# A change to a kernel

A Trainium2 kernel in Tile. Each change is traced through the code before it is run; then its result is given, and at the end why.

## The inputs

From the reference program:

~~~python
D_MODEL = 1024
BATCH = 1
SEQ = 1024
DEPTH = 2
GRID_W = 64
CTX_LEN = 256
EPS = 1e-6
LRU_WIDTH = D_MODEL
LRU_HEADS = 8
LRU_HEAD_DIM = LRU_WIDTH // LRU_HEADS
LRU_C = 8.0
CONV_W = 4
CONV_LEFT = 2
FNET_WIDTH = D_MODEL
FNET_GROUPS = 4
FNET_GROUP_DIM = FNET_WIDTH // FNET_GROUPS
EVEN_IN = 2 * (LRU_WIDTH + FNET_WIDTH)
EVEN_MIX = LRU_WIDTH + FNET_WIDTH
RET_HEADS = 4
RET_QK_DIM = D_MODEL // RET_HEADS
RET_V_DIM = 2 * D_MODEL // RET_HEADS
RET_QK = RET_HEADS * RET_QK_DIM
RET_MIX = RET_HEADS * RET_V_DIM
ODD_IN = 2 * RET_QK + 2 * RET_MIX
CHUNK = 128
ROPE_THETA = 10000.0
ROPE_FREQS = RET_QK_DIM // 4
kernel_name = 'hybrid_rglru_fourier_retention_prefix_trunk'
_drawn_inputs = setup_inputs
def setup_inputs(seed: int = 0):
    key = jax.random.key(seed)
    ks = jax.random.split(key, 21)
    n_even = (DEPTH + 1) // 2
    n_odd = DEPTH // 2
    f32 = jnp.float32
    def nrm(k, shape, scale):
        return scale * jax.random.normal(k, shape, f32)
    u = jax.random.uniform(ks[16], (n_even, 2, LRU_WIDTH), f32, 0.9, 0.999)
    a = u ** (1.0 / LRU_C)
    base_lg = jnp.log1p(-jnp.exp2(-5.0 - jnp.arange(RET_HEADS, dtype=f32)))
    return {
        'x': nrm(ks[0], (BATCH, SEQ, D_MODEL), 1.0),
        'c': nrm(ks[1], (BATCH, D_MODEL), 1.0),
        'ctx': nrm(ks[2], (BATCH, CTX_LEN, D_MODEL), 1.0),
        'c_ctx': nrm(ks[3], (D_MODEL,), 1.0),
        'mod_w': nrm(ks[4], (DEPTH, D_MODEL, 3 * D_MODEL), D_MODEL ** -0.5),
        'mod_b': nrm(ks[5], (DEPTH, 3 * D_MODEL), 0.01),
        'pre_g': 1.0 + nrm(ks[6], (DEPTH, D_MODEL), 0.02),
        'post_g': 1.0 + nrm(ks[7], (DEPTH, D_MODEL), 0.02),
        'mix_w_in': nrm(ks[8], (n_even, D_MODEL, EVEN_IN), D_MODEL ** -0.5),
        'mix_w_out': nrm(ks[9], (n_even, EVEN_MIX, D_MODEL), EVEN_MIX ** -0.5),
        'conv_w': nrm(ks[10], (n_even, CONV_W, LRU_WIDTH), CONV_W ** -0.5),
        'conv_b': nrm(ks[11], (n_even, LRU_WIDTH), 0.01),
        'lru_wa': nrm(ks[12], (n_even, 2, LRU_HEADS, LRU_HEAD_DIM, LRU_HEAD_DIM), LRU_HEAD_DIM ** -0.5),
        'lru_ba': nrm(ks[13], (n_even, 2, LRU_WIDTH), 0.01),
        'lru_wx': nrm(ks[14], (n_even, 2, LRU_HEADS, LRU_HEAD_DIM, LRU_HEAD_DIM), LRU_HEAD_DIM ** -0.5),
        'lru_bx': nrm(ks[15], (n_even, 2, LRU_WIDTH), 0.01),
        'lru_lam': jnp.log(a) - jnp.log1p(-a),
        'fnet_w': nrm(ks[17], (n_even, FNET_GROUPS, FNET_GROUP_DIM, FNET_GROUP_DIM), FNET_GROUP_DIM ** -0.5),
        'ret_w_in': nrm(ks[18], (n_odd, D_MODEL, ODD_IN), D_MODEL ** -0.5),
        'ret_w_out': nrm(ks[19], (n_odd, RET_MIX, D_MODEL), RET_MIX ** -0.5),
        'ret_log_gamma': base_lg * jnp.exp(nrm(ks[20], (n_odd, 2, RET_HEADS), 0.05)),
    }
def setup_inputs(seed=0):
    import zlib
    import numpy as np
    out = dict(_drawn_inputs(seed))
    spreads = {}
    factors = {'post_g': 2.754, 'conv_b': 4.414, 'lru_ba': 30.412, 'lru_bx': 8.0}
    for name, (base, spread) in spreads.items():
        noise = np.random.default_rng([zlib.crc32(name.encode()), seed]).standard_normal(out[name].shape)
        drawn = base * np.exp(spread * noise) if base else spread * noise
        out[name] = jnp.asarray(drawn.astype(out[name].dtype))
    for name, factor in factors.items():
        out[name] = (out[name] * factor).astype(out[name].dtype)
    return out
~~~

## The kernel

This version passes the check below. Parts that the changes do not touch are left out, as marked.

~~~python
from contextlib import ExitStack
import numpy as np
import concourse.bass as bass
import concourse.tile as tile
from concourse import mybir
F32 = mybir.dt.float32
F32R = mybir.dt.float32r
AF = mybir.ActivationFunctionType
ALU = mybir.AluOpType
AX = mybir.AxisListType
PSUM = bass.MemoryType.PSUM
DRAM = bass.MemoryType.DRAM
P = 128
D = 1024
T = 1024
TC = 256
NT = T + TC
KT = D // P
EPS = 1e-6
H = 4
NCH = T // P
OW0, OW1, OWE, OWF = [120, 140, 120, 150]
SBB = 9
# ... lines 24 to 26 left out
GT = "aux"
# ... lines 28 to 40 left out
SPB = 4
XI = 4
CHUNKS = [(256, 512), (768, 512), (0, 256)]
def build(nc, tc, I, out, dbg=None):
# ... lines 45 to 47 left out
def _build(ctx, nc, tc, I, out, dbg):
    def mm(o, a, b, start, stop):
        nc.tensor.matmul(o, lhsT=a, rhs=b, start=start, stop=stop)
    def low(o, x, h, eng=None):
        hh = h.bitcast(F32)
        if eng is nc.gpsimd:
            nc.gpsimd.tensor_tensor(out=o, in0=x, in1=hh, op=ALU.subtract)
        else:
            nc.vector.tensor_tensor(out=o, in0=x, in1=hh, op=ALU.subtract)
    def split(x, h, l, he="a", le="v"):
        if he == "a":
            nc.scalar.copy(h, x)
        else:
            nc.vector.tensor_copy(h, x)
        low(l, x, h, nc.gpsimd if le == "g" else None)
    def acc3(o, ah, al, bh, bl, start, stop):
        mm(o, ah, bh, start, False)
        mm(o, ah, bl, False, False)
        mm(o, al, bh, False, stop)
    def pool(name, bufs=1, side=None, space=None):
        kw = dict(name=name, bufs=bufs)
        if side:
            kw["side"] = side
        if space:
            kw["space"] = space
        if space is not DRAM:
            kw["reuse_waits"] = "tile"
        return tc.alloc_tile_pool(**kw)
# ... lines 76 to 79 left out
    qk_d = dram.tile([H, P, NCH, 512], F32, name="qk_d")
    qs_d = dram.tile([H, NCH, P, 768], F32, name="qs_d")
    k_d = dram.tile([H, 10, P, 256], F32, name="k_d")
    v_d = dram.tile([H, 10, P, 2, 512], F32, name="v_d")
    g_d = dram.tile([H, P, NCH, 4, P], F32, name="g_d")
    s_d = dram.tile([H, P, 1024], F32, name="s_d")
# ... lines 86 to 110 left out
    def softplus():
# ... lines 112 to 115 left out
        nc.scalar.activation(t[2], t[1], AF.Exp, scale=-1.0)
# ... lines 117 to 129 left out
    def mod_flush():
        while late:
            late.pop(0)()
    def mod_cols(l, parts, f, pl=None):
        a = ps.tile([P, 512], F32, tag="aux", name="mod_a", bufs=4)
# ... lines 135 to 151 left out
        def columns():
            c = ps.tile([P, 512], F32, tag="aux", name="mod_c", bufs=4)
# ... lines 154 to 164 left out
        late.append(columns)
    def rstd_into(r, ss):
        nc.scalar.activation(r, ss, AF.Sqrt, bias=eps_t, scale=1.0 / D)
        nc.vector.reciprocal(r, r)
    def rstd_cols(ss, cn, res, dg, wait=1):
        n = cn // P
        o = ps.tile([P, 512], F32, tag="aux", name="ssb", bufs=4)
        for i in range(n):
            for k, a in enumerate(ss):
                mm(o[:, i:i + 1], a[:, i * P:(i + 1) * P], ones[:, 0:1], k == 0, k == len(ss) - 1)
        r = cp.tile([P, 4], F32, tag="rcol", name="rcol", bufs=2)
        rstd_into(r[:, :n], o[:, :n])
        for i in range(n):
            nc.scalar.activation(dg[:, i * P:(i + 1) * P], ident, AF.Copy, scale=r[:, i:i + 1])
        for _ in range(wait):
            yield
        b = ps.tile([P, 512], F32, tag="aux", name="rbc", bufs=4)
# ... lines 182 to 196 stand in the diff
        raw = wp.tile([P, 8, P], F32, tag="wr", name="wr", bufs=WRB)
        wh = wp.tile([P, 8, P], F32R, tag="wh", name="wh", bufs=2)
        wl = wp.tile([P, 8, P], F32R, tag="wl", name="wl", bufs=2)
        if off:
            with tc.high_priority(offset=off):
                nc.sync.dma_start(raw, src)
                split(raw, wh, wl, le=le)
        else:
            nc.sync.dma_start(raw, src)
# ... lines 206 to 212 stand in the diff
        c0, cn = CHUNKS[ci]
        for f in range(KT):
            nc.sync.dma_start(xr[f][:, c0:c0 + cn], I["cT"][:, f, :] if c0 == 0 else I["xT"][:, f, c0 - TC:c0 - TC + cn])
    def stats(ci):
        c0, cn = CHUNKS[ci]
        o = ps.tile([P, 512], F32, tag="aux", name="ss", bufs=4)
        for f in range(KT):
            sq = sp.tile([P, 512], F32, tag="sq", name="sq", bufs=4)
            nc.scalar.activation(sq[:, :cn], xr[f][:, c0:c0 + cn], AF.Square)
            mm(o[:, :cn], ones, sq[:, :cn], f == 0, f == KT - 1)
        rstd_into(rs[:, c0:c0 + cn], o[:, :cn])
    def normed(f, ci):
        c0, cn = CHUNKS[ci]
        x = xr[f][:, c0:c0 + cn]
        nc.vector.tensor_tensor(out=x, in0=x, in1=rs[:, c0:c0 + cn], op=ALU.mult)
    def make_h(f, ci):
        c0, cn = CHUNKS[ci]
        s = slice(c0, c0 + cn)
        hh, hl = hx[f][ci]
        j = 1 if c0 == 0 else 0
        x = xr[f][:, s]
        nc.scalar.activation(x, x, AF.Identity, bias=sh[:, 0, f, j:j + 1], scale=gs[:, 0, f, j:j + 1])
        split(x, hh, hl, he="a" if ci == 0 else "v", le="v" if ci == 1 else "g")
    for ci in range(3):
# ... lines 237 to 240 left out
    for ci in range(3):
# ... lines 242 to 246 left out
    pre = [(0, ci, ps.tile([P, 512], F32, tag="mm", name="pj", bufs=4)) for ci in range(3)]
    pre.append((1, 0, ps.tile([P, 512], F32, tag="mm", name="pj", bufs=4)))
    for f in range(KT + LAG):
        if f < KT:
            mod_cols(0, (0, 1), f, sp)
        if 0 < f <= KT:
            late.pop(0)()
# ... lines 254 to 259 left out
        if k >= 0:
            for t, ci, o in pre:
                acc3(o[:, :CHUNKS[ci][1]], w2[t][0][:, k, :], w2[t][1][:, k, :], *hx[k][ci], k == 0, k == KT - 1)
    sp.release()
    def first_tile(t):
        wh, wl = w2[t]
        for ci, (c0, cn) in enumerate(CHUNKS):
# ... lines 267 to 269 left out
            else:
                o = ps.tile([P, 512], F32, tag="mm", name="pj", bufs=4)
                for k in range(KT):
                    acc3(o[:, :cn], wh[:, k, :], wl[:, k, :], *hx[k][ci], k == 0, k == KT - 1)
            yield c0, cn, o
    def gemm(wh, wl, xs, chunks, name, kouter=False, tag="mm"):
        os_ = [ps.tile([P, 512], F32, tag="mm", name=name, bufs=4) for _ in chunks] if kouter else None
        if kouter:
            for k in range(KT):
                for o, ci in zip(os_, chunks):
                    acc3(o[:, :CHUNKS[ci][1]], wh[:, k, :], wl[:, k, :], *xs[k][ci], k == 0, k == KT - 1)
        for i, ci in enumerate(chunks):
            c0, cn = CHUNKS[ci]
            if kouter:
                o = os_[i]
            else:
                o = ps.tile([P, 512], F32, tag=tag, name=name, bufs=4)
                for k in range(KT):
                    acc3(o[:, :cn], wh[:, k, :], wl[:, k, :], *xs[k][ci], k == 0, k == KT - 1)
            yield c0, cn, o
    def proj0(n, off, kouter=False, tag="mm"):
        if n in (0, 16):
            yield from first_tile(n // 16)
            return
        wh, wl = wtile(I["win"][n], off)
        yield from gemm(wh, wl, hx, range(3), "pj", kouter, tag)
    lq = pool("lrub", side="right")
    lp = pool("lru", side="right")
# ... lines 298 to 308 left out
    def channel_mats(g):
# ... lines 310 to 313 left out
        pc = ps.tile([P, 2, 256], F32, tag="aux", name="cwp", bufs=4)
# ... lines 315 to 320 left out
        nc.scalar.copy(f_, pc)
        split(f_, h_, l_)
        return f_, h_, l_
    def four_z(n):
# ... lines 325 to 327 left out
        for c0, cn, o in proj0(n, OW0):
            d0 = T + 1 if c0 == 0 else c0 - TC
            nc.scalar.copy(z[:, d0:d0 + cn], o[:, :cn])
# ... lines 331 to 334 left out
        for c0, cn, o in proj0(16 + n, OW1, tag=GT):
# ... lines 336 to 340 left out
    def mod_next():
        mod_flush()
        mod_cols(*rest.pop(0))
    def lru_in(n):
# ... lines 345 to 348 left out
        for c0, cn, o in proj0(n, OW1):
            d0 = c0 + 2 if c0 == 0 else c0 + 4
            nc.scalar.copy(xa[:, d0:d0 + cn], o[:, :cn])
# ... lines 352 to 356 left out
    def lru_conv(n, xa):
# ... lines 358 to 368 left out
        split(z, zh, zl, he="v")
# ... lines 370 to 373 left out
    for n in range(8):
# ... lines 375 to 377 left out
        split(gr, gh, gl, he="v")
# ... lines 379 to 386 left out
        for d in range(2):
            for gi, dst in ((0, r[d]), (1, b[d])):
                for (z0, cn), (c0, _) in zip(ZCH, CHUNKS):
                    o = ps.tile([P, 512], F32, tag="aux", name="pg", bufs=4)
                    acc3(o[:, :cn], gh[:, 2 * d + gi, :], gl[:, 2 * d + gi, :], zh[:, z0:z0 + cn], zl[:, z0:z0 + cn], True, True)
                    intab(nc.scalar.activation(dst[:, c0:c0 + cn], o[:, :cn], AF.Sigmoid, bias=lrub[:, gi, d, n:n + 1], scale=1.0))
# ... lines 393 to 397 left out
        for d in range(2):
            intab(nc.scalar.activation(t[d], r[d], AF.Tanh, scale=sp8[:, d, n:n + 1]))
# ... lines 400 to 422 left out
    def stage(cn):
        return stg.tile([P, 512], F32, tag="st", name="st", bufs=12)[:, :cn]
    def load_raw(src, chunks):
        for k in range(KT):
            raw = {}
            for ci in chunks:
                c0, cn = CHUNKS[ci]
                if c0 == 0:
                    if k % 2 == 0:
                        rc = stage(512)
                        nc.sync.dma_start(rc.rearrange("p (k t) -> p k t", k=2), src[k:k + 2, :, 0:TC].rearrange("k p t -> p k t"))
                    raw[ci] = rc[:, (k % 2) * TC:(k % 2 + 1) * TC]
                else:
                    raw[ci] = stage(512)
                    nc.sync.dma_start(raw[ci], src[k, :, c0:c0 + cn])
            yield raw
    def load_y(raws, xs, le="v"):
        for k, raw in enumerate(raws):
            for ci in raw:
                xs[k][ci] = xtile1(k, ci)
                split(raw[ci], *xs[k][ci], he="v" if ci == 2 else "a", le="v" if ci == 2 else le)
            yield
# ... lines 445 to 449 left out
    COSE, COSO, SINE, SINO = (0, 258), (258, 256), (514, 256), (770, 258)
# ... lines 451 to 457 left out
        for c0, cn, o in proj0(24 + n, OW0, kouter):
            intab(nc.scalar.activation(sgb[:, c0:c0 + cn], o[:, :cn], AF.Silu))
        return sgb
    def dft_tables():
        for j in range(2):
            for b in range(2):
# ... lines 464 to 466 left out
                split(dr, dh[:, j, s], dl[:, j, s], he="v", le="g")
    for g in range(4):
        cf, ch, cl = channel_mats(g) if g else cw0
        zz = []
        for ct in range(2):
# ... lines 472 to 479 left out
            for e, op in ((0, ALU.add), (1, ALU.subtract)):
# ... lines 481 to 487 left out
            zz.append(t)
        zx = [fq.tile([1, 512], F32R, tag=f"zx{p}", name=f"zx{p}") for p in "hl"]
        split(zz[0][1][0:1, :], *zx)
        zcx, zsx = zz[0][2][0:1, :], zz[0][0][0:1, :]
        for i, (a, b) in enumerate(zip(*zz)):
# ... lines 493 to 495 left out
            else:
                nc.vector.tensor_tensor(out=b, in0=a, in1=b, op=ALU.add if i < 3 else ALU.subtract)
# ... lines 498 to 500 left out
        for e in range(2):
            zh = fq.tile([P, 512], F32R, tag=f"zh{e}", name=f"zh{e}")
            zl = fq.tile([P, 512], F32R, tag=f"zl{e}", name=f"zl{e}")
            split(zz[1][1 + 2 * e], zh, zl)
            zf.append((zz[1][2 + 2 * e], zh, zl))
# ... lines 506 to 509 left out
        side = iter(())
        if g == 3:
            sgb[1] = gate_b(7, True)
            mod_flush()
            wp.release()
            lc = pool("l1c", side="right")
            stg = pool("stage", side="right")
            yx = [[None] * 3 for _ in range(KT)]
            side = load_y(load_raw(ya_d, [0, 2]), yx, "g")
        A = {}
        Ac = []
        for e in range(2):
            wc, zh, zl = zf[e]
            for par in range(2):
                pa = ps.tile([P, 2, 256], F32, tag="aux", name="pa", bufs=4)
                for j in range(2):
                    s = slice(par * 256 + j * P, par * 256 + (j + 1) * P)
                    acc3(pa[:, j, :], zh[:, s], zl[:, s], ch[:, e, :], cl[:, e, :], True, e == 1)
                    if e == 0:
                        acc3(pa[:, j, :], zx[0][:, s], zx[1][:, s], ch[0:1, 1, :], cl[0:1, 1, :], False, True)
                ah = fp.tile([P, 2, 256], F32R, tag=f"ah{e}{par}", name="ah")
                al = fp.tile([P, 2, 256], F32R, tag=f"al{e}{par}", name="al")
                split(pa, ah, al)
                A[e, par] = (ah, al)
                next(side, None)
            pa = ps.tile([P, 2, 256], F32, tag="aux", name="pac", bufs=4)
# ... lines 536 to 538 left out
            a = fp.tile([P, 256], F32, tag=f"ac{e}", name="ac")
            nc.scalar.copy(a, pa[:, 0, :])
            Ac.append(a)
        for ct in range(2):
            cs = slice(ct * P, (ct + 1) * P)
            pn = ps.tile([P, 512], F32, tag="aux", name="pn", bufs=4)
# ... lines 545 to 552 left out
            def dftmm(e, par, blk):
                next(side, None)
                o = ps.tile([P, 512], F32, tag="aux", name="pd", bufs=4)
                b0, bn = blk
                ah, al = A[e, par]
                for j in range(2):
                    acc3(o[:, :bn], ah[:, j, cs], al[:, j, cs], dh[:, j, b0:b0 + bn], dl[:, j, b0:b0 + bn], j == 0, j == 1)
                return o
            pe = dftmm(0, 0, COSE)
            po = dftmm(0, 1, COSO)
            spe = fp.tile([P, 258], F32, tag="spe", name="spe")
            nc.scalar.activation(spe[:, 0:258:2], pe[:, 0:258:2], AF.Identity, bias=nb[:, 0:1], scale=1.0)
            nc.scalar.activation(spe[:, 1:258:2], pe[:, 1:258:2], AF.Identity, bias=nb[:, 2:3], scale=1.0)
            u = fp.tile([P, 256], F32, tag="u", name="u")
            nc.vector.tensor_tensor(out=u, in0=spe[:, 0:256], in1=po[:, 0:256], op=ALU.add)
            w = spe[:, 0:256]
            nc.vector.tensor_tensor(out=w, in0=spe[:, 0:256], in1=po[:, 0:256], op=ALU.subtract)
# ... lines 570 to 572 left out
            nc.scalar.copy(sqe, qe[:, 0:256])
# ... lines 574 to 576 left out
            nc.vector.tensor_tensor(out=x, in0=sqe, in1=qo[:, 0:256], op=ALU.subtract)
            y = fp.tile([P, NT], F32, tag="y", name="y", bufs=1)
            L = TC
            nc.vector.tensor_tensor(out=y[:, L:L + 256], in0=u, in1=v, op=ALU.subtract)
            nc.vector.tensor_tensor(out=y[:, L + 1023:L + 768:-1], in0=u[:, 1:], in1=v[:, 1:], op=ALU.add)
            nc.vector.tensor_tensor(out=y[:, L + 512:L + 256:-1], in0=w, in1=x, op=ALU.add)
            nc.vector.tensor_tensor(out=y[:, L + 513:L + 768], in0=w[:, 1:], in1=x[:, 1:], op=ALU.subtract)
            nc.vector.tensor_tensor(out=y[:, L + 256:L + 257], in0=spe[:, 256:257], in1=qo[:, 256:257], op=ALU.subtract)
            nc.vector.tensor_tensor(out=y[:, L + 768:L + 769], in0=spe[:, 256:257], in1=qo[:, 256:257], op=ALU.add)
            pcx = ps.tile([P, 2, 130], F32, tag="aux", name="pcx", bufs=4)
# ... lines 587 to 589 left out
            nc.scalar.activation(spc[:, 0:130:2], pcx[:, 0, 0:130:2], AF.Identity, bias=nb[:, 1:2], scale=1.0)
            nc.scalar.activation(spc[:, 1:130:2], pcx[:, 0, 1:130:2], AF.Identity, bias=nb[:, 3:4], scale=1.0)
            nc.vector.tensor_tensor(out=y[:, 0:129], in0=spc[:, 0:129], in1=pcx[:, 1, 0:129], op=ALU.subtract)
# ... lines 593 to 595 left out
    for _ in side:
# ... lines 597 to 599 left out
    fq.release()
    fp.release()
    fc.release()
    fz.release()
    wa, wb = [pool(f"w1{i}", side="right") for i in "ab"]
    turn = [0, 0]
    def w1tile(src, off, le="g"):
        i = turn[0] % 4
        turn[0] += 1
        raw = (wb if i // 2 else wa).tile([P, 4, 256], F32, tag="wr", name="wr1", bufs=2)
        if i == 3:
            wh, wl = [wb.tile([P, 4, 256], F32R, tag=n, name="w1") for n in ("sx", "sy")]
        else:
            wh, wl = [(wb if i // 2 else wa).tile([P, 4, 256], F32R, tag=n, name="w1", bufs=2 - i // 2) for n in ("wh", "wl")]
        with tc.high_priority(offset=off):
            nc.sync.dma_start(raw, src)
            split(raw, wh, wl, le=le)
        return wh, wl
# ... lines 618 to 624 stand in the diff
        wh, wl = [w.rearrange("p k (j m) -> p (k j) m", j=2) for w in (wh, wl)]
        yield from gemm(wh, wl, xs, chunks, "po", kouter)
    ssum = ep.tile([P, NT], F32, name="ssum")
    mskE = stage(512).rearrange("p (a n) -> p a n", n=P)
    nc.sync.dma_start(mskE, I["mskE"])
    lg = lc.tile([P, 8], F32, name="lg")
    nc.sync.dma_start(lg, I["lg"].partition_broadcast(P))
    kx = lc.tile([P, 8], F32, name="kx")
    nc.sync.dma_start(kx, I["kx"])
    qd = lc.tile([P, H, 2], F32, name="qd")
    kd = lc.tile([P, H, 6], F32, name="kd")
    cdec = lc.tile([P, 8], F32, name="cdec")
    msk = stg.tile([P, H, P], F32, name="msk")
    for d in range(2):
        for h in range(H):
            sc = lg[:, d * H + h:d * H + h + 1]
            nc.scalar.activation(qd[:, h, d:d + 1], kx[:, 6 + d:7 + d], AF.Exp, scale=sc)
            for a, b in ((d, d + 1), (2 + 2 * d, 4 + 2 * d)):
                nc.scalar.activation(kd[:, h, a:b], kx[:, a:b], AF.Exp, scale=sc)
            t = stage(P)
            nc.scalar.activation(t, mskE[:, 2 * d, :], AF.Exp, scale=sc)
# ... lines 646 to 650 left out
    nc.scalar.activation(cdec, lg, AF.Exp, scale=128.0)
    nc.vector.tensor_scalar(out=kd, in0=kd, scalar1=1.0 / 16, scalar2=None, op0=ALU.mult)
    def first_half(chunks):
        for f in range(KT):
            for c0, cn, o in outproj0(f, 0, yx, chunks, f == KT - 1):
                nc.scalar.copy(acc[f][cidx[c0]], o[:, :cn])
            yield
    def second_half(chunks):
        for f in range(KT):
            for c0, cn, o in outproj0(f, 1, yx, chunks):
                s = slice(c0, c0 + cn)
                a = acc[f][cidx[c0]]
# ... lines 663 to 671 left out
            yield
    def load_xi(f, ci, t):
        c0, cn = CHUNKS[ci]
# ... lines 675 to 677 left out
    def boundary(ci):
        c0, cn = CHUNKS[ci]
        s = slice(c0, c0 + cn)
        j = 1 if c0 == 0 else 0
        for f in range(KT):
            hx[f][ci] = xtile1(f, ci)
        res = []
        xi = [load_xi(f, ci, stage(cn)) for f in range(XI)]
        yield from rstd_cols([ssum[:, s]], cn, res, stage(cn), RW[ci])
        r = res[0]
        for f in range(KT):
            x_ = xi.pop(0)
            a = acc[f][ci]
            nc.vector.tensor_tensor(out=a, in0=a, in1=r, op=ALU.mult)
            nc.vector.scalar_tensor_tensor(out=a, in0=a, scalar=gp[:, 0, f, j:j + 1], in1=x_, op0=ALU.mult, op1=ALU.add)
            if f + XI < KT:
                xi.append(load_xi(f + XI, ci, stage(cn)))
# ... lines 695 to 704 left out
            yield
        for _ in range(BW1 if ci == 1 else BW):
            yield
        yield from rstd_cols([ssum[:, s]], cn, res, stage(cn), RW[ci])
        r2 = res[1]
        normed_.add(ci)
        def h1(f):
            a = acc[f][ci]
            nc.vector.tensor_tensor(out=a, in0=a, in1=r2, op=ALU.mult)
            nc.scalar.activation(a, a, AF.Identity, bias=sh[:, 1, f, j:j + 1], scale=gs[:, 1, f, j:j + 1])
            return a
        if ci != 1:
            for f in range(KT):
                split(h1(f), *hx[f][ci], le="g" if ci else "v")
                yield
            return
        for k in range(4):
            a, c = acc[k][0], acc[k + 4][0]
            b, d = h1(k), h1(k + 4)
            comb["d"][k] = hx[k + 4][1]
            comb["t1"][k] = hx[k][1]
            split(d, *hx[k + 4][1])
            yield
            t1 = stage(512)
            nc.vector.tensor_tensor(out=t1, in0=b, in1=a, op=ALU.subtract)
            split(t1, *hx[k][1])
            nc.gpsimd.tensor_tensor(out=b, in0=d, in1=b, op=ALU.subtract)
            yield
            nc.vector.tensor_tensor(out=d, in0=d, in1=t1, op=ALU.subtract)
            nc.vector.tensor_tensor(out=c, in0=c, in1=d, op=ALU.subtract)
            yield
            yield
    def steps(gen, n):
        for _ in range(n):
            if next(gen, 0) == 0:
                return
    def both(*gens):
        gens = list(gens)
        while gens:
            for g in list(gens):
                if next(g, 0) == 0:
                    gens.remove(g)
                else:
                    yield
    hx = [[None] * 3 for _ in range(KT)]
    side = load_y(load_raw(ya_d, [1]), yx, "g")
# ... lines 751 to 753 left out
    for f in range(KT):
        if f == 6:
            got += [next(raws) for _ in range(4)]
        next(first)
        if f < 6:
            steps(side, 2)
    def rest_of(got, raws):
        yield from got
        yield from raws
# ... lines 763 to 768 left out
    for f in range(KT):
        if f == BF:
            got = list(raws)
        next(first)
# ... lines 773 to 775 left out
    for _ in second_half([1]):
# ... lines 777 to 780 left out
    for k in range(4):
        comb["a"][k] = hx[k][0]
        comb["c"][k] = hx[k + 4][0]
# ... lines 784 to 789 left out
    def tok_group(w, j, name):
        o = ps.tile([P, 512], F32, tag="aux", name=name, bufs=4)
        for k in range(KT):
            x = [t[:, j * P:(j + 1) * P] for t in hx[k][2]]
            acc3(o[:, 0:256], *x, w(0, k, ALLC), w(1, k, ALLC), k == 0, k == KT - 1)
        return o[:, 0:256]
    def ctx_out(w, h, j, i):
        o = tok_group(w, j, "pkc")
        if i:
            t = stage(512).bitcast(F32R)
            split(o, t[:, 0:256], t[:, 256:512])
            nc.sync.dma_start(v_d[h, j, :, :, (i - 1) * 256:i * 256], t.bitcast(F32).rearrange("p (a c) -> p a c", a=2))
        else:
            t = stage(256)
            nc.scalar.copy(t, o)
            nc.scalar.dma_start(k_d[h, j], t)
    def v_out(h, half, hf, x):
        for i in range(2):
            j = 2 + 4 * hf + 2 * i
            t = stage(512).bitcast(F32R)
            split(x[i], t, x[i].bitcast(F32R))
            for e, a, y in ((nc.scalar, 0, t.bitcast(F32)), (nc.sync, 1, x[i])):
                e.dma_start(v_d[h, j:j + 2, :, a, half * 256:(half + 1) * 256].rearrange("j p c -> p j c"),
                            y.rearrange("p (j c) -> p j c", j=2))
    def tok_product(x, wh, wl, tag):
        os_ = [ps.tile([P, 512], F32, tag=tag, name="pst", bufs=4) for _ in range(2)]
        for j in range(4):
            c = slice(j * P, (j + 1) * P)
            for k in range(4):
                acc3(os_[j // 2][:, j % 2 * 256:(j % 2 + 1) * 256], x[k][0][:, c], x[k][1][:, c], wh[:, k, :], wl[:, k, :],
# ... lines 820 to 823 left out
    for h in range(H):
        for i in range(3):
# ... lines 826 to 829 left out
            if i == 1:
                X = tok_product(comb["a"], *w.t[0], "mm")
                s1 = [stage(512) for _ in range(2)]
                for m in range(2):
                    nc.scalar.copy(s1[m], X[m])
                    nc.scalar.dma_start(s_d[h, :, m * 512:(m + 1) * 512], s1[m])
                X = tok_product(comb["c"], *w.t[1], "mm")
                C = [stage(512) for _ in range(2)]
# ... lines 838 to 842 left out
    ac.release()
    ep.release()
    tx = pool("spare")
    def again(f, ci):
        return al.tile([P, 512], F32R, tag=f"acc{f}{CHUNKS[ci][0]}", name=f"t{f}")
    def last_parts():
        steps(bd, 99)
        yield
        yield
        over = tx.tile([P, 512], F32R, name="spare")
        for n in ("t2", "t3", "t4"):
            for k in range(4):
                if n == "t2":
                    x, p = acc[k + 4][1], [xp.tile([P, 512], F32R, tag=f"xc{i}", name=f"xt{i}") for i in (k, k + 4)]
                elif n == "t3":
                    x, p = acc[k][1], [again(k, 0), again(k + 4, 1)]
                else:
                    x, p = acc[k + 4][0], [again(k, 1), over]
                split(x, *p, le="vg"[k % 2] if n == "t2" else "v")
                comb[n][k] = p
# ... lines 863 to 868 stand in the diff
    def load_qk(h, c):
        x = stage(512)
        nc.sync.dma_start(x, qk_d[h, :, c])
        return x
    def chunk_k(h, c, x):
        o = ps.tile([P, 384], F32, tag="aux", name="pkt", bufs=4)
        for m in range(2):
            mm(o[:, 256:384], x[:, m * P:(m + 1) * P], x[:, 256 + m * P:256 + (m + 1) * P], m == 0, m == 1)
        for m in range(2):
            nc.tensor.transpose(o[:, m * P:(m + 1) * P], x[:, m * P:(m + 1) * P], ident)
        t = stage(256)
        nc.scalar.copy(t, o[:, 0:256])
        nc.scalar.dma_start(k_d[h, 2 + c], t)
        t = stage(256).bitcast(F32R)
        f = t[:, P:2 * P]
        nc.vector.tensor_tensor(out=f.bitcast(F32), in0=o[:, 256:384], in1=msk[:, h, :], op=ALU.mult)
        split(f.bitcast(F32), t[:, 0:P], f)
        nc.sync.dma_start(qs_d[h, c, :, 512:768], t.bitcast(F32))
        t = stage(512).bitcast(F32R)
        split(x[:, 256:512], t[:, 0:256], t[:, 256:512])
        nc.sync.dma_start(qs_d[h, c, :, 0:512], t.bitcast(F32))
    def rope_out(h, col, hf, a, b):
        cs, sn = rope[:, 0, hf * 512:(hf + 1) * 512], rope[:, 1, hf * 512:(hf + 1) * 512]
        tm = [stage(512) for i in range(4)]
        for i, (x, y) in enumerate(((a, cs), (b, sn), (b, cs), (a, sn))):
            nc.vector.tensor_tensor(out=tm[i], in0=x, in1=y, op=ALU.mult)
        for m, op in ((0, ALU.subtract), (1, ALU.add)):
            t = tm[2 * m]
            nc.gpsimd.tensor_tensor(out=t, in0=t, in1=tm[2 * m + 1], op=op)
            nc.sync.dma_start(qk_d[h, :, hf * 4:(hf + 1) * 4, col + m * P:col + (m + 1) * P], t.rearrange("p (c n) -> p c n", n=P))
    def qk_out(h, half, hf, x):
        rope_out(h, 256 - 256 * half, hf, *x)
    def g_out(h, half, hf, x):
# ... lines 902 to 905 left out
    def unit(i, tokens_out, emit, h, side):
        A = {}
        with tc.high_priority(offset=OWR):
            for j, (n, ct, kh) in enumerate((("a", 0, 0), ("c", 1, 0), ("d", 1, 1), ("b", 0, 1))):
                A[n] = (wb if j // 2 else wa).tile([P, 4, 256], F32, tag="wr", name="wr3", bufs=2)
                nc.sync.dma_start(A[n], I["w1"][i + ct, :, 4 * kh:4 * kh + 4, :])
            A["s1"], A["s2"] = [wb.tile([P, 4, 256], F32R, tag=n, name="wr3").bitcast(F32) for n in ("sx", "sy")]
            nc.gpsimd.tensor_tensor(out=A["s1"], in0=A["c"], in1=A["d"], op=ALU.add)
            nc.gpsimd.tensor_tensor(out=A["s2"], in0=A["s1"], in1=A["a"], op=ALU.subtract)
            A["s3"] = A["c"]
            nc.gpsimd.tensor_tensor(out=A["c"], in0=A["a"], in1=A["c"], op=ALU.subtract)
        def product(n, hn):
            with tc.high_priority(offset=OWS):
                if n == "s4":
                    A["s4"] = A["s2"]
                    nc.gpsimd.tensor_tensor(out=A["s4"], in0=A["b"], in1=A["s2"], op=ALU.subtract)
                q = turn[1] % 3 // 2
                turn[1] += 1
                wh, wl = [(wb if q else wa).tile([P, 4, 256], F32R, tag=n, name="w3", bufs=2 - q) for n in ("wh", "wl")]
                split(A[n], wh, wl)
            x = comb[hn]
            tag = "mm" if hn in ("a", "t1", "d") else "aux"
            os_ = [ps.tile([P, 512], F32, tag=tag, name="pst", bufs=4) for _ in range(2)]
            for j in range(4 if tokens_out else 2):
                c = slice(j * P, (j + 1) * P)
                for k in range(4):
                    first, last = k == 0, k == 3
                    if tokens_out:
                        acc3(os_[j // 2][:, j % 2 * 256:(j % 2 + 1) * 256], x[k][0][:, c], x[k][1][:, c], wh[:, k, :], wl[:, k, :],
                             first, last)
                    else:
                        acc3(os_[j], wh[:, k, c], wl[:, k, c], *x[k], first, last)
            next(side, None)
            return os_
        def add(p, q, o=None):
            r = o or [stage(512) for _ in range(2)]
# ... lines 942 to 944 left out
        def tmp(n):
            return [w3_.tile([P, 512], F32, tag=f"{n}{i}", name=n) for i in range(2)]
        s1 = [stage(512) for _ in range(2)]
# ... lines 948 to 950 left out
        else:
            X = product("a", "a")
            for m in range(2):
                nc.scalar.copy(s1[m], X[m])
# ... lines 955 to 959 left out
        u = add(u, product("s3", "t3"), u)
        emit(h, 1, 1, add(u, Z))
        emit(h, 0, 1, add(v, product("s4", "d")))
        emit(h, 1, 0, add(u, product("d", "t4")))
    def chunks_k(h):
        yield
        xs = [load_qk(h, 0), load_qk(h, 1)]
        yield
        for c in range(NCH):
            if c + 2 < NCH:
# ... lines 970 to 985 stand in the diff
    wa.release()
    stg.release()
    xp.release()
# ... lines 989 to 998 stand in the diff
        t = gk_.tile([P, 2, 512], F32R, tag="v", name="vp", bufs=VB)
# ... lines 1000 to 1012 stand in the diff
        def load(f):
            t = gp_.tile([P, c, n], F32R, tag="wl" if c > 1 and f == 6 else "wh", name="fxi", bufs=WB).bitcast(F32)
            nc.sync.dma_start(t, x1_d[f:f + c, :, t0:t0 + n].rearrange("k p t -> p k t"))
            for i in range(c):
                xi[f + i] = t[:, i, :]
        for f in range(0, min(4 * c, KT), c):
            if f < 3 * c or c > 1:
                load(f)
        res = []
        dg = gp_.tile([P, 512], F32R, tag="wl", name="dg", bufs=WB).bitcast(F32)[:, :n]
        st = rstd_cols([fss[t0][:, :n]], n, res, dg)
        def rows(f):
            for i in range(f, f + 2):
# ... lines 1026 to 1028 left out
                nc.sync.dma_start(out[:, i, t0:t0 + n], t)
                if c == 1 and i + 3 < KT:
                    load(i + 3)
        return [lambda: next(st), lambda: next(st)] + [lambda f=f: rows(f) for f in range(0, KT, 2)]
    kept = {}
    def outproj1(h, t0, n, ys, f):
        if f in kept:
            wh, wl = kept[f]
        else:
            raw = gp_.tile([P, 4, P], F32, tag="wr", name="wr2", bufs=2)
            if h < H - 1:
# ... lines 1040 to 1047 stand in the diff
        c = slice(t0 % 512, t0 % 512 + n)
        for k in range(4):
            acc3(o, wh[:, k, :], wl[:, k, :], ys[0][:, k, c], ys[1][:, k, c], k == 0, k == 3)
        dst = hacc[f][:, t0:t0 + n]
        if h == 0:
            nc.scalar.copy(dst, o)
        else:
            nc.vector.tensor_tensor(out=dst, in0=dst, in1=o, op=ALU.add)
        if h == H - 1:
            if not fss:
                t = gk_.tile([P, 2, 512], F32R, tag="v", name="fss", bufs=VB).bitcast(F32).rearrange("p a n -> p (a n)")
                fss.update({0: t[:, 0:512], 512: t[:, 512:768], 768: t[:, 768:1024]})
            ss = fss[t0][:, :n]
            if f == 0:
                nc.scalar.activation(ss, dst, AF.Square)
            else:
                sq = gp_.tile([P, 512], F32R, tag="wl", name="fsq", bufs=WB).bitcast(F32)[:, :n]
                nc.scalar.activation(sq, dst, AF.Square)
# ... lines 1066 to 1068 left out
                if t0 == 512:
                    todo[FI:FI] = jobs[:1]
                    todo[FJ:FJ] = jobs[1:2]
                    todo.extend(jobs[2:])
                elif t0:
                    todo[:0] = jobs[:2]
                    todo.extend(jobs[2:])
                else:
                    for i, job in enumerate(jobs):
                        todo.insert(FI * i, job)
# ... lines 1079 to 1138 stand in the diff
        mv = gp_.tile([P, 4], F32, tag="mv", name="mv", bufs=3)
        nc.vector.bn_stats(st6, o)
        nc.vector.bn_aggr(mv[:, 0:2], st6)
        nc.scalar.activation(mv[:, 2:3], mv[:, 1:2], AF.Sqrt, bias=eps_t, scale=1.0)
        nc.vector.reciprocal(mv[:, 2:3], mv[:, 2:3])
        nc.vector.tensor_scalar(out=o, in0=o, scalar1=mv[:, 0:1], scalar2=mv[:, 2:3], op0=ALU.subtract, op1=ALU.mult)
        yield
        pt = ps.tile([P, 4, P], F32, tag="aux", name="pt", bufs=4)
        for m in range(4):
            nc.tensor.transpose(pt[:, m, :], o[:, m * P:(m + 1) * P], ident)
# ... lines 1149 to 1155 stand in the diff
    todo = []
    nxt = left_states(0)
    st = next(nxt)
    for _ in nxt:
        pass
    def finish(h, c, st, gen):
        next(gen, None)
        parts = []
        if c % 4 == 3 and (c == 3 or h < H - 1):
            parts = [(c // 4 * 512, 512)]
        elif h == H - 1 and c in (5, 7):
            parts = [((c - 1) * P, 256)]
        for t0, n in parts:
            todo.extend([lambda f=f, h=h, t0=t0, n=n, ys=st["ys"]: outproj1(h, t0, n, ys, f) for f in range(KT)])
    def pop(n):
        for _ in range(n):
            if todo:
                todo.pop(0)()
    late1 = None
    for h in range(H):
        nxt = left_states(h + 1) if h < H - 1 else iter(())
        st2 = None
        for c in range(NCH):
            gen = fwd_chunk(h, st, c)
            next(gen)
            if h >= MH:
                pop(MP)
            if late1:
                finish(*late1)
            late1 = (h, c, st, gen)
            r = next(nxt, None)
            st2 = r or st2
            pop(POPS[c] - MP if h == H - 1 else 2)
        st = st2
    finish(*late1)
    while todo:
        todo.pop(0)()
    ps.release()
# ... lines 1194 to 1199 stand in the diff
def _consts():
    f32 = np.float32
    c = {}
    c["ident"] = np.eye(P, dtype=f32)
    sel = np.zeros((P, 2), f32)
    for j in range(4):
        sel[32 * j, 0] = 1
        sel[32 * j + 1, 1] = 1
    c["sel"] = sel
    p = np.arange(P)
# ... lines 1210 to 1224 left out
    col = np.tile(np.arange(64, dtype=f32), 16)
    ang = np.concatenate([inv[:, None] * row[None, :], inv[:, None] * col[None, :]], axis=0).astype(np.float64)
# ... lines 1227 to 1231 left out
def _layout(x, c, ctx, c_ctx, mod_w, mod_b, pre_g, post_g, mix_w_in, mix_w_out, conv_w, conv_b,
            lru_wa, lru_ba, lru_wx, lru_bx, lru_lam, fnet_w, ret_w_in, ret_w_out, ret_log_gamma):
    a = {}
    col = lambda v: v.reshape(*v.shape[:-1], -1, P)
# ... lines 1236 to 1254 left out
    qk = r[:, 0:2048].reshape(D, 2, H, 2, 2, 64).transpose(0, 2, 1, 4, 3, 5).reshape(D, H, 2, 256)
    v = r[:, 2048:4096].reshape(D, H, 2, 256)
    g = r[:, 4096:].reshape(D, H, 2, 256)
    w1 = np.concatenate([qk, v, g], axis=2).reshape(KT, P, H * 6, 256)
    a["w1"] = w1.transpose(2, 1, 0, 3)
    a["wout1"] = ret_w_out[0].reshape(H, 4, P, KT, P).transpose(0, 3, 2, 1, 4)
    a["lg"] = ret_log_gamma.reshape(8)
    return a
def kernel(**inputs):
# ... lines 1264 to 1266 left out
    arrays, I = {}, {}
    given = _layout(**{k: np.asarray(v) for k, v in inputs.items()})
    given.update(_consts())
    for name, v in given.items():
        v = np.ascontiguousarray(v)
        arrays[f"in_{name}"] = v
        I[name] = nc.dram_tensor(f"in_{name}", v.shape, mybir.dt.from_np(v.dtype), kind="ExternalInput").ap()
# ... lines 1274 to 1279 left out
~~~

## The check

Each version is built for the chip and then run in the instruction-level simulator with its race detector on. The run must end, and the outputs must be finite and agree with the reference within bounds. A version can fail by a data race, a semaphore race, a deadlock, NaN or inf, wrong values, a read of memory that it has not written, or a refusal by the build. The simulator fills memory that was never written with NaN and refuses most reads of bytes that still belong to an earlier tile. Tile gives a tile its slot at its first write; tiles of one tag take their slots in the order in which the code first writes them, while other ready work may be reordered; a deadlock over slots is found when the kernel is built.

## Change 1, to the kernel above

~~~diff
--- before.py
+++ after.py
@@ -182,15 +182,14 @@
         mm(b[:, :cn], ones, dg, True, True)
         res.append(b[:, :cn])
         yield
+    x0p = pool("xopa")
     xp = pool("xop")
-    def xtile(k):
-        return [xtile1(k, ci) for ci in range(3)]
     def xtile1(k, ci):
         c0, cn = CHUNKS[ci]
         if c0 == 0:
             t = xp.tile([P, 2, cn], F32R, tag=f"xc{k}", name=f"xc{k}")
             return [t[:, i, :] for i in range(2)]
-        return [xp.tile([P, cn], F32R, tag=f"x{p}{k}{c0}", name=f"x{p}{k}") for p in "hl"]
+        return [(xp if ci else x0p).tile([P, cn], F32R, tag=f"x{p}{k}{c0}", name=f"x{p}{k}") for p in "hl"]
     wp = pool("w0", side="right")
     ps = pool("ps0", space=PSUM)
     def wtile(src, off=0, le="g"):
@@ -206,7 +205,10 @@
             split(raw, wh, wl, le=le)
         return wh, wl
     sp = pool("start")
-    hx = [xtile(f) for f in range(KT)]
+    hx = [[None] * 3 for _ in range(KT)]
+    for ci, fs in ((0, range(KT)), (1, range(4)), (2, range(KT)), (1, range(4, KT))):
+        for f in fs:
+            hx[f][ci] = xtile1(f, ci)
     xr = [sp.tile([P, NT], F32, tag=f"xr{f}", name=f"xr{f}") for f in range(KT)]
     rs = sp.tile([P, NT], F32, name="rs")
     def load_x(ci):
@@ -618,7 +620,10 @@
     al = pool("accl")
     ep = pool("ep")
     ac = pool("accc")
-    acc = [[(al if c0 else ac).tile([P, cn], F32, tag=f"acc{f}{c0}", name=f"acc{f}") for c0, cn in CHUNKS] for f in range(KT)]
+    acc = [[None] * 3 for _ in range(KT)]
+    for f, ci in ([(f, f // 4) for f in range(KT)] + [(f, 1 - f // 4) for f in range(KT)] + [(f, 2) for f in range(KT)]):
+        c0, cn = CHUNKS[ci]
+        acc[f][ci] = (al if c0 else ac).tile([P, cn], F32, tag=f"acc{f}{c0}", name=f"acc{f}")
     cidx = {c0: ci for ci, (c0, _) in enumerate(CHUNKS)}
     def outproj0(f, half, xs, chunks, kouter=False):
         wh, wl = w1tile(I["wout0"][f, half], OWE, WE[half][f % 2])
@@ -863,6 +868,7 @@
                 if n == "t4" and k < 3:
                     over = again(k + 4, 0)
             yield
+    w3_ = pool("stsum")
     rp = pool("rope")
     rope = rp.tile([P, 2, T], F32, name="rope")
     nc.sync.dma_start(rope, I["rope"])
@@ -970,16 +976,75 @@
                 xs.append(load_qk(h, c + 2))
             chunk_k(h, c, xs.pop(0))
             yield
-    w3_ = pool("stsum")
+    def state_tiles(i):
+        if i < KT:
+            return [x0p.tile([P, 512], F32R, tag=f"x{p}{i}256", name="sb") for p in "hl"]
+        t = gp_.tile([P, 2, 512], F32R, tag="sb", name="sb", bufs=1)
+        return [t[:, m, :] for m in range(2)]
+    places = list(range(SBB))
+    placed = {}
+    def state(h, c):
+        i = placed[h, c] = places.pop(0)
+        return [t.bitcast(F32) for t in state_tiles(i)]
+    def kdecay(kr, col, kh, kl):
+        nc.scalar.activation(kh, kr, AF.Copy, scale=col)
+        nc.vector.scalar_tensor_tensor(out=kl, in0=kr, scalar=col, in1=kh.bitcast(F32), op0=ALU.mult, op1=ALU.subtract)
+    def dstate(ks, vs, m, o, start, stop):
+        acc3(o, ks[0][:, m * P:(m + 1) * P], ks[1][:, m * P:(m + 1) * P], vs[0], vs[1], start, stop)
+    sb0 = [None] * NCH
+    def first_states():
+        js = [0, 1] + [2 + c for c in range(7, 0, -1)]
+        def load(i):
+            kr = stage(512)[:, 0:256]
+            nc.sync.dma_start(kr, k_d[0, js[i]])
+            v = [xp.tile([P, 512], F32R, tag=f"x{p}{i % 4}768", name="vp") for p in "hl"]
+            for a in range(2):
+                nc.sync.dma_start(v[a].bitcast(F32), v_d[0, js[i], :, a, :])
+            return kr, v
+        def keys(i, kr):
+            t = stage(512).bitcast(F32R)
+            col = kd[:, 0, 4 + i:5 + i] if i < 2 else kd[:, 0, 1:2]
+            kdecay(kr, col, t[:, 0:256], t[:, 256:512])
+            return t[:, 0:256], t[:, 256:512]
+        ld = [load(0), load(1)]
+        yield
+        ks = [keys(j, ld[j][0]) for j in range(2)]
+        ld += [load(2), load(3)]
+        sb0[7] = state(0, 7)
+        for m in range(2):
+            o = ps.tile([P, 512], F32, tag="aux", name="pds", bufs=4)
+            for j in range(2):
+                dstate(ks[j], ld[j][1], m, o, j == 0, j == 1)
+            nc.scalar.copy(sb0[7][m], o)
+        yield
+        for i in range(2, 9):
+            k = keys(i, ld[i][0])
+            if i + 2 < 9:
+                ld.append(load(i + 2))
+            c = 9 - i
+            sb0[c - 1] = state(0, c - 1)
+            for m in range(2):
+                o = ps.tile([P, 512], F32, tag="aux", name="pds", bufs=4)
+                dstate(k, ld[i][1], m, o, True, True)
+                nc.vector.scalar_tensor_tensor(out=sb0[c - 1][m], in0=sb0[c][m], scalar=cdec[:, H:H + 1], in1=o,
+                                               op0=ALU.mult, op1=ALU.add)
+            yield
+    def last_side(side, gen):
+        for i in range(7):
+            next(side, None)
+            for _ in range((0, 0, 1, 1, 2, 2, 3)[i]):
+                next(gen, None)
+            yield
     for h in range(H):
         unit(h * 6, False, qk_out, h, iter(()) if h else last_parts())
+        if h == H - 1:
+            rp.release()
         side = chunks_k(h)
         unit(h * 6 + 2, True, v_out, h, side)
-        unit(h * 6 + 4, False, g_out, h, side)
+        unit(h * 6 + 4, False, g_out, h, side if h < H - 1 else last_side(side, first_states()))
         for _ in side:
             pass
     w3_.release()
-    rp.release()
     tx.release()
     al.release()
     wb.release()
@@ -989,10 +1054,27 @@
     gk_ = pool("retk")
     gp_ = pool("retb")
     ga_ = pool("reta")
+    held = {}
+    def hold(p, shape, dt, tag, bufs):
+        held[tag] = p.tile(shape, dt, tag=tag, name=tag, bufs=bufs)
+    def rtile(p, shape, dt, tag, bufs):
+        if tag in held:
+            return held.pop(tag)
+        return p.tile(shape, dt, tag=tag, name=tag, bufs=bufs)
+    hold(gk_, [P, 256], F32, "kr", 2)
+    hold(gk_, [P, 256], F32R, "kh", 2)
+    hold(gk_, [P, 256], F32R, "kl", 2)
+    hold(gp_, [P, 768], F32R, "qt", 2)
+    hold(gp_, [P, 4, P], F32, "gt", 2)
+    hold(gp_, [P, 512], F32, "hn", 2)
+    hold(gp_, [P, 2, 512], F32, "sf", 3)
+    hold(ga_, [P, 2, 512], F32R, "sp", SPB)
+    for n in ("yh", "yl"):
+        hold(ga_, [P, 4, 512], F32R, n, 2)
     hacc = [ga_.tile([P, T], F32, tag=f"ha{f}", name=f"ha{f}") for f in range(KT)]
     fss = {}
     def load_k(h, j):
-        kr = gk_.tile([P, 256], F32, tag="kr", name="kr", bufs=2)
+        kr = rtile(gk_, [P, 256], F32, "kr", 2)
         nc.sync.dma_start(kr, k_d[h, j])
         return kr
     def load_v(h, j):
@@ -1000,13 +1082,10 @@
         nc.sync.dma_start(t.bitcast(F32), v_d[h, j])
         return t[:, 0, :], t[:, 1, :]
     def kdec(kr, col):
-        kh = gk_.tile([P, 256], F32R, tag="kh", name="kh", bufs=2)
-        kl = gk_.tile([P, 256], F32R, tag="kl", name="kl", bufs=2)
-        nc.scalar.activation(kh, kr, AF.Copy, scale=col)
-        nc.vector.scalar_tensor_tensor(out=kl, in0=kr, scalar=col, in1=kh.bitcast(F32), op0=ALU.mult, op1=ALU.subtract)
+        kh = rtile(gk_, [P, 256], F32R, "kh", 2)
+        kl = rtile(gk_, [P, 256], F32R, "kl", 2)
+        kdecay(kr, col, kh, kl)
         return kh, kl
-    def dstate(ks, vs, m, o, start, stop):
-        acc3(o, ks[0][:, m * P:(m + 1) * P], ks[1][:, m * P:(m + 1) * P], vs[0], vs[1], start, stop)
     def final(t0, n):
         c = 512 // n
         xi = {}
@@ -1040,8 +1119,7 @@
                 wh = gp_.tile([P, 4, P], F32R, tag="wh", name="wh2", bufs=WB)
                 wl = gp_.tile([P, 4, P], F32R, tag="wl", name="wl2", bufs=WB)
             else:
-                w = gp_.tile([P, 2, 512], F32R, tag="sb", name="wk", bufs=SBB)
-                wh, wl = kept[f] = [w[:, i, :].rearrange("p (k m) -> p k m", k=4) for i in range(2)]
+                wh, wl = kept[f] = [t.rearrange("p (k m) -> p k m", k=4) for t in state_tiles(places.pop(0))]
             nc.sync.dma_start(raw, I["wout1"][h, f])
             split(raw, wh, wl, le="g")
         o = ps.tile([P, 512], F32, tag="mm", name="ph", bufs=4)[:, :n]
@@ -1079,60 +1157,70 @@
     def left_states(h):
         st = {"sb": [None] * NCH, "v": [None] * NCH}
         kv = [(load_k(h, j), load_v(h, j)) for j in range(2)]
-        st["sf"] = gp_.tile([P, 2, 512], F32, tag="sf", name="sf", bufs=3)
-        st["sb"][7] = gp_.tile([P, 2, 512], F32, tag="sb", name="sb", bufs=SBB)
+        sf = rtile(gp_, [P, 2, 512], F32, "sf", 3)
+        st["sf"] = [sf[:, m, :] for m in range(2)]
+        if h:
+            st["sb"][7] = state(h, 7)
+        else:
+            st["sb"] = sb0
         for d, dst in ((1, st["sb"][7]), (0, st["sf"])):
+            if d and not h:
+                continue
             ks = [kdec(kv[j][0], kd[:, h, 2 + 2 * d + j:3 + 2 * d + j]) for j in range(2)]
             for m in range(2):
                 o = ps.tile([P, 512], F32, tag="aux", name="pds", bufs=4)
                 for j in range(2):
                     dstate(ks[j], kv[j][1], m, o, j == 0, j == 1)
-                nc.scalar.copy(dst[:, m, :], o)
+                nc.scalar.copy(dst[m], o)
         yield st
+        if h == 0:
+            return
         for c in range(7, 0, -1):
             kb = kdec(load_k(h, 2 + c), kd[:, h, 1:2])
             v = load_v(h, 2 + c)
             if c >= VK:
                 st["v"][c] = v
             sb = st["sb"]
-            sb[c - 1] = gp_.tile([P, 2, 512], F32, tag="sb", name="sb", bufs=SBB)
+            sb[c - 1] = state(h, c - 1)
             for m in range(2):
                 o = ps.tile([P, 512], F32, tag="aux", name="pds", bufs=4)
                 dstate(kb, v, m, o, True, True)
-                nc.vector.scalar_tensor_tensor(out=sb[c - 1][:, m, :], in0=sb[c][:, m, :], scalar=cdec[:, H + h:H + h + 1], in1=o,
+                nc.vector.scalar_tensor_tensor(out=sb[c - 1][m], in0=sb[c][m], scalar=cdec[:, H + h:H + h + 1], in1=o,
                                                op0=ALU.mult, op1=ALU.add)
             yield None
     def fwd_chunk(h, st, c):
         sf, sb = st["sf"], st["sb"]
-        qt = gp_.tile([P, 768], F32R, tag="qt", name="qt", bufs=2)
+        qt = rtile(gp_, [P, 768], F32R, "qt", 2)
         nc.sync.dma_start(qt.bitcast(F32), qs_d[h, c])
-        gt = gp_.tile([P, 4, P], F32, tag="gt", name="gt2", bufs=2)
+        gt = rtile(gp_, [P, 4, P], F32, "gt", 2)
         nc.sync.dma_start(gt, g_d[h, :, c])
         vh, vl = st["v"][c] or load_v(h, 2 + c)
         qh, ql = [qt[:, 256 * a:256 * (a + 1)].rearrange("p (m n) -> p m n", m=2) for a in range(2)]
         on = ps.tile([P, 512], F32, tag="mm", name="po", bufs=4)
         acc3(on, qt[:, 512:512 + P], qt[:, 512 + P:768], vh, vl, True, True)
-        o = gp_.tile([P, 512], F32, tag="hn", name="hn", bufs=2)
+        o = rtile(gp_, [P, 512], F32, "hn", 2)
         nc.scalar.copy(o, on)
         for d, sd in ((1, sb[c]), (0, sf)):
             od = ps.tile([P, 512], F32, tag="mm", name="po", bufs=4)
             for m in range(2):
-                stp = ga_.tile([P, 2, 512], F32R, tag="sp", name="stp", bufs=SPB)
+                stp = rtile(ga_, [P, 2, 512], F32R, "sp", SPB)
                 sth, stl = stp[:, 0, :], stp[:, 1, :]
-                split(sd[:, m, :], sth, stl, le="g" if d and m else "v")
+                split(sd[m], sth, stl, le="g" if d and m else "v")
                 acc3(od, qh[:, m, :], ql[:, m, :], sth, stl, m == 0, m == 1)
             nc.vector.scalar_tensor_tensor(out=o, in0=od, scalar=qd[:, h, d:d + 1], in1=o, op0=ALU.mult, op1=ALU.add)
+        places.append(placed.pop((h, c)))
         if "o" in dbg:
             od = gp_.tile([P, 512], F32, tag="od", name="od", bufs=1)
             nc.vector.tensor_copy(od, o)
             nc.sync.dma_start(dbg["o"][h, c], od)
         if c < 7:
             kf = kdec(load_k(h, 2 + c), kd[:, h, 0:1])
-            sf2 = gp_.tile([P, 2, 512], F32, tag="sf", name="sf", bufs=3)
+            sf2 = rtile(gp_, [P, 2, 512], F32, "sf", 3)
+            sf2 = [sf2[:, m, :] for m in range(2)]
             for m in range(2):
                 po = ps.tile([P, 512], F32, tag="aux", name="pds", bufs=4)
                 dstate(kf, (vh, vl), m, po, True, True)
-                nc.vector.scalar_tensor_tensor(out=sf2[:, m, :], in0=sf[:, m, :], scalar=cdec[:, h:h + 1], in1=po,
+                nc.vector.scalar_tensor_tensor(out=sf2[m], in0=sf[m], scalar=cdec[:, h:h + 1], in1=po,
                                                op0=ALU.mult, op1=ALU.add)
             st["sf"] = sf2
         st6 = gp_.tile([P, 6], F32, tag="st6", name="st6", bufs=3)
@@ -1149,7 +1237,7 @@
         yf = gp_.tile([P, 4, P], F32, tag="yf", name="yf", bufs=1)
         nc.vector.tensor_tensor(out=yf, in0=pt, in1=gt, op=ALU.mult)
         if c % 4 == 0:
-            st["ys"] = (ga_.tile([P, 4, 512], F32R, tag="yh", name="yh", bufs=2), ga_.tile([P, 4, 512], F32R, tag="yl", name="yl", bufs=2))
+            st["ys"] = [rtile(ga_, [P, 4, 512], F32R, n, 2) for n in ("yh", "yl")]
         cs = slice((c % 4) * P, (c % 4 + 1) * P)
         ys = st["ys"]
         split(yf, ys[0][:, :, cs], ys[1][:, :, cs], le="g")
@@ -1194,6 +1282,7 @@
     ga_.release()
     gp_.release()
     gk_.release()
+    x0p.release()
     lc.release()
     cp.release()
     dram.release()
~~~

### Trace

1. Hunks in order.
 - `x0p = pool("xopa")` goes below `xp`. The `c0 == 256` halves (ci 0) move there, and `xtile` is removed.
 - `hx` is filled by a list of (ci, fs) pairs, `acc` by a list of (f, ci) pairs.
 - `w3_` is allocated before `rp`, and `rp` is released inside the h loop.
 - `state_tiles`, `places`, `placed`, `state`, `kdecay`, `first_states` and `last_side` are new. Head 0's backward states are computed during the last `unit`.
 - `held`, `hold` and `rtile` create the first tile of several tags early.
 - `kept` weights and backward states use `state_tiles` instead of the `sb` tag with `SBB` slots.
 - `left_states` and `fwd_chunk` index states as lists, and `x0p.release()` stands near the end.

2. Filling of `hx`. ci 0 takes f 0..7; ci 1 takes 0..3 and later 4..7; ci 2 takes 0..7. That is 24 entries, each once. `acc` takes (0..3, 0), (4..7, 1), then (0..3, 1), (4..7, 0), then (0..7, 2), also 24. Both keep their old tags; apart from the pool of the ci 0 halves of `hx`, only the creation order changes. No printed line still calls `xtile`.

3. Pool nesting. On the left the order is x0p, xp, later al, ep, ac. After `ac.release()` and `ep.release()` come tx, w3_, rp. Releases run rp, w3_, tx, al, then xp, and x0p after ga_, gp_, gk_. Each is last-in first-out on its side. Is `rope` read after the early `rp.release()`? Only `rope_out` reads it, through `qk_out`, which is the emit of `unit(h * 6, ...)`. At h = 3 that call stands above the release.

4. Space. Before, `sb` took 9 × 4096 = 36864 bytes per partition in `gp_`. Now x0p keeps 16 tiles × 2048 = 32768 and `sb` one slot of 4096, together 36864. The last phase does not grow, and rp with w3_ coexist as before.

5. Step count of `first_states`. It yields once after the first loads, once after state 7, and 7 times for i = 2..8: 9 yields. `last_side` gives 0+0+1+1+2+2+3 = 9 nexts. A non-token unit has seven products, by the Winograd names a, c, t1, t2, t3, d, t4, each ending in `next(side, None)`. So the ninth step is reached and every entry of `sb0` is filled. `for _ in side` still drains `chunks_k`.

6. Does a state overwrite an operand that is still needed? Place i is `x{p}{i}256`, the tile of `hx[i][0]`: `comb["a"]` for 0..3 and `comb["c"]` for 4..7. Place 0 is taken at gen step 2, after product 4; `a` is the first product. Places 1 and 2 follow product 5, places 3 and 4 follow product 6, and 5, 6, 7 follow product 7. The closing lines run `s3·t3`, `s4·d`, `d·t4` as products 5 to 7, so `c` lies among the first four, ahead of place 4.

7. Value tiles are `x{p}{i % 4}768`, the halves of `comb["t1"]`, while `comb["d"]` sits at k + 4 and is not touched. The first load stands at gen step 1, after product 3, so no read of `t1` stands below it if `t1` is among products 1 to 3. The lines holding products 2 to 4 are left out. The `tag` choice alternates banks as a (mm), then aux, then t1 (mm), which fits third place. Nothing printed contradicts it, but it is not proved.

8. Reuse of the four value pairs. At i = 2, `load(4)` takes pair 0, last read by the two-term product of gen step 2. At i = 4, `load(6)` takes pair 2, read at i = 2. At i = 6, `load(8)` takes pair 0, read at i = 4. No load needs a slot whose reader comes later in the code.

9. Values of the first states. js = 0, 1, 9, 8, ..., 3. Columns 4 and 5 equal the old `2 + 2 * d + j` at d = 1; the rest use column 1. At i = 2, c = 7 gives `sb0[6]` from `sb0[7]` and j = 9; at i = 5, c = 4 gives `sb0[3]` with j = 6; at i = 8, c = 1 gives `sb0[0]` with j = 3. The decay is `cdec[:, H:H + 1]`, the old expression at h = 0. k_d and v_d of head 0 are written in earlier units and their context loop, before these reads in code.

10. PSUM. `product` calls `next(side)` before its pair is evacuated. At product 7 two aux tiles are held, and the three gen steps use two each, each read inside its own step. Two of four slots remain for turnover. By its reads the `add` that frees the held pair depends only on earlier products; it also needs two stage slots, taken after those of the gen steps, and then it can run as ready work. No cycle appears.

11. Stage slots. kr tiles add two or three live, keys one or two. At product 5 `chunks_k` ends: 5 token products plus 5 here meet its 10 yields. Its xs holds at most one by then. The unit's own stage tiles are `s1` and the outputs of `add` without `o`, while `tmp` draws from `w3_`. The body of `g_out` is left out, so the exact peak cannot be formed.

12. Places. After `first_states` the list is [8]. Head 0, c = 0: `fwd_chunk` runs to its first yield, past `places.append(placed.pop((h, c)))`, giving [8, 0's place]; `next(nxt)` then takes 8 for (1, 7). Each later trip appends one and takes one, through c = 7 for (1, 0). One place is left over. Place 8 needs `gp_`, which exists by then. The append follows the splits that read `sb[c]`, so a new tile waits only on reads above it.

13. Can `places.pop(0)` in `outproj1` find the list empty? At h = 3 no states are taken. After chunk 4 there are 1 + 5 = 6 places, then 7, 8, 9. The jobs of chunks 0..3 are queued after chunk 4, and 8 are needed. `POPS` and `MP` are left out, so the pace is unseen. The former nine-slot `sb` ring offered the same number of free slots at the same point, so the demand is not changed, but an early pop would now fail at build rather than wait.

14. `held`. The first `rtile` call takes the early tile and later ones make new tiles with equal shape, dtype and bufs: kr, kh, kl, qt, gt, hn, sf, sp, yh, yl. Each held tile is first written at that first use, so the order within each tag holds. With h = 0, `left_states` skips d = 1, sets `st["sb"] = sb0`, fills `sf`, yields and returns. `st["v"][c]` is None, so `load_v` runs in `fwd_chunk`.

15. Operands. `kdecay` on the vector engine has SBUF inputs starting at partition 0; state updates read one PSUM tensor, `o`. The Trainium skill's PSUM page lets VectorE take at most one tensor input from PSUM, which holds here. Values go by DMA as `bitcast(F32)` and are multiplied as F32R, and each product fills at most 512 fp32 columns, one bank.

16. Weighing. The riskiest new access is `load(0)` writing `x{p}0768`, the tile of `comb["t1"][0]`. It is ordered if t1 is among the first three products, which `(0, 0, 1, ...)[i]` appears built for, but the lines are left out. Next is the pace of `places.pop(0)` against `POPS`. No printed line shows a fault, so the forecast is a pass.

Verdict before the run: it passes the check (chance of passing: 77 in 100).

### Result

The version passed the check. It also gave the right result on a Trainium2 chip.

## Why change 1 passed

A near version deadlocked:

~~~text
DeadlockException: Deadlock detected!
Tile sb_14029 (needed by I-14035, InstTensorScalarPtr from kernel.py::1189) is waiting for a slot of tag 'xh0256' of pool 'xopa' (bufs=1); all of that tag's slots are held by sb_13472.
Tile sb_14030 (needed by I-14040, InstTensorScalarPtr from kernel.py::1189) is waiting for a slot of tag 'xl0256' of pool 'xopa' (bufs=1); all of that tag's slots are held by sb_13473.
Tile pds_14181 (needed by I-14182, InstMatmult from kernel.py::50) is waiting for a slot of tag 'aux' of pool 'ps0' (bufs=4); all of that tag's slots are held by pds_14031, pds_14036, pds_14124, pds_14129.
[cut]
~~~

From that version to this one (the hunks that bear on the fault; 2 others are left out):

~~~diff
--- before.py
+++ after.py
@@ -978,13 +978,13 @@
             yield
     def state_tiles(i):
-        i %= SBB
         if i < KT:
             return [x0p.tile([P, 512], F32R, tag=f"x{p}{i}256", name="sb") for p in "hl"]
         t = gp_.tile([P, 2, 512], F32R, tag="sb", name="sb", bufs=1)
         return [t[:, m, :] for m in range(2)]
-    nsb = [0]
-    def state():
-        nsb[0] += 1
-        return [t.bitcast(F32) for t in state_tiles(nsb[0] - 1)]
+    places = list(range(SBB))
+    placed = {}
+    def state(h, c):
+        i = placed[h, c] = places.pop(0)
+        return [t.bitcast(F32) for t in state_tiles(i)]
     def kdecay(kr, col, kh, kl):
         nc.scalar.activation(kh, kr, AF.Copy, scale=col)
@@ -1011,5 +1011,5 @@
         ks = [keys(j, ld[j][0]) for j in range(2)]
         ld += [load(2), load(3)]
-        sb0[7] = state()
+        sb0[7] = state(0, 7)
         for m in range(2):
             o = ps.tile([P, 512], F32, tag="aux", name="pds", bufs=4)
@@ -1162,5 +1161,5 @@
         st["sf"] = [sf[:, m, :] for m in range(2)]
         if h:
-            st["sb"][7] = state()
+            st["sb"][7] = state(h, 7)
         else:
             st["sb"] = sb0
@@ -1183,5 +1182,5 @@
                 st["v"][c] = v
             sb = st["sb"]
-            sb[c - 1] = state()
+            sb[c - 1] = state(h, c - 1)
             for m in range(2):
                 o = ps.tile([P, 512], F32, tag="aux", name="pds", bufs=4)
@@ -1210,4 +1209,5 @@
                 acc3(od, qh[:, m, :], ql[:, m, :], sth, stl, m == 0, m == 1)
             nc.vector.scalar_tensor_tensor(out=o, in0=od, scalar=qd[:, h, d:d + 1], in1=o, op0=ALU.mult, op1=ALU.add)
+        places.append(placed.pop((h, c)))
         if "o" in dbg:
             od = gp_.tile([P, 512], F32, tag="od", name="od", bufs=1)
~~~

The fragile point is which place head 1's backward states take while head 0 is still read. States are made from 7 down to 0, so (0, 7) sits in place 0 and (0, 0) in place 7, but `fwd_chunk` reads them from c = 0 upward: place 7 is freed first and place 0 last. `places.append(placed.pop((h, c)))` follows the splits that read `sb[c]`, and `state` takes `places.pop(0)`. In head 0 the list goes [8], then [8, 7]. (1, 7) takes 8, and after chunk 1 (1, 6) takes 7, whose readers stand above it.

The near version used `i %= SBB` over `nsb[0]`. It gave 8 to (1, 7) and then 0 to (1, 6). Place 0 is `xh0256` and `xl0256` with one slot each, held by (0, 7) until chunk 7. The message names those two tags, wanted by an `InstTensorScalarPtr`, which matches the `scalar_tensor_tensor` writing `sb[c - 1]`. That tiles 13472 and 13473 are (0, 7) is likely; the message gives only ids. `pds_14031` and `pds_14036` are likely the PSUM operands of the two stuck writes. With `pds_14124` and `pds_14129` they hold all four `aux` slots, so `pds_14181` cannot start. How the cycle closes is inferred: the forward chunks on the way to chunk 7, whose reads free (0, 7), need `aux` tiles (`pds`, `pt`) themselves.

The deciding rule, that a tile waits until its tag's slot is free, is in the message; the two orders are in the code. The near version was refused at build; this one also ran correctly on the chip.

The trace in hindsight. The forecast was right. Step 12 decided it: it traced [8], then the append and the pop, and noted that a new tile waits only on reads above it. It did not say that states are released in the reverse of their creation order, which is what breaks a fixed rotation. Recounted: 9 yields against 0+0+1+1+2+2+3 = 9; 16 × 2048 + 4096 = 36864 bytes; 1 + 5 = 6 places after chunk 4. Steps 7, 11 and 13 rested on left-out lines: the place of t1 among the products, the token unit's five products and the stage peak, and `POPS` with `MP`. The pass settles that this build finds no slot deadlock or empty list there.

To carry over. When a rotating tag is replaced by separately named single-slot places, list the order in which places are filled and the order in which their last readers come; if states are read in the reverse of creation, a fixed modulo rotation asks first for the place that is freed last.
